# A change to a kernel

A Trainium2 kernel in Tile. Each change is traced through the code before it is run; then its result is given, and at the end why.

## The inputs

From the reference program:

~~~python
D_MODEL = 1024
BATCH = 1
SEQ = 128
DEPTH = 2
DEC_BATCH = 1
DEC_SEQ = 256
PAST_LEN = 128
GRID_W = 64
MIX_WIDTH = D_MODEL
A_WIDTH = MIX_WIDTH // 2
A_HEADS = 4
A_V_DIM = A_WIDTH // A_HEADS
A_QK_DIM = A_V_DIM // 2
B_WIDTH = MIX_WIDTH // 4
C_WIDTH = MIX_WIDTH - A_WIDTH - B_WIDTH
C_GROUPS = 4
C_GROUP_DIM = C_WIDTH // C_GROUPS
CHUNK = 128
CONV_W = 3
D_FF = 4 * D_MODEL
Q_BLOCK = 128
ROPE_BASE = 10000.0
ROPE_AXIS_DIM = A_QK_DIM // 2
IN_WIDTH = 3 * A_WIDTH + 3 * B_WIDTH + 2 * C_WIDTH
EPS = 1e-6
kernel_name = 'hybrid_diffattn_conv_chunkmlp_prefix_dit'
_drawn_inputs = setup_inputs
def setup_inputs(seed: int = 0) -> dict:
    key = jax.random.key(seed)
    ks = jax.random.split(key, 24)
    n = lambda k, s, sc: jax.random.normal(k, s, jnp.float32) * sc
    return {
        'x_prompt': n(ks[0], (BATCH, SEQ, D_MODEL), 1.0),
        'x_sample': n(ks[1], (DEC_BATCH, DEC_SEQ, D_MODEL), 1.0),
        'cache_k': n(ks[2], (DEC_BATCH, DEPTH, PAST_LEN, A_HEADS, 2 * A_QK_DIM), 1.0),
        'cache_v': n(ks[3], (DEC_BATCH, DEPTH, PAST_LEN, A_HEADS, A_V_DIM), 1.0),
        'c': n(ks[4], (DEC_BATCH, D_MODEL), 1.0),
        'c_ctx': n(ks[5], (D_MODEL,), 1.0),
        'w_mod': n(ks[6], (DEPTH, D_MODEL, 6 * D_MODEL), 0.5 * D_MODEL ** -0.5),
        'b_mod': n(ks[7], (DEPTH, 6 * D_MODEL), 0.02),
        'norm_mix': 1.0 + n(ks[8], (DEPTH, D_MODEL), 0.02),
        'norm_mlp': 1.0 + n(ks[9], (DEPTH, D_MODEL), 0.02),
        'w_in': n(ks[10], (DEPTH, D_MODEL, IN_WIDTH), D_MODEL ** -0.5),
        'lam_q1': n(ks[11], (DEPTH, A_QK_DIM), 0.1),
        'lam_k1': n(ks[12], (DEPTH, A_QK_DIM), 0.1),
        'lam_q2': n(ks[13], (DEPTH, A_QK_DIM), 0.1),
        'lam_k2': n(ks[14], (DEPTH, A_QK_DIM), 0.1),
        'subln': 1.0 + n(ks[15], (DEPTH, A_V_DIM), 0.02),
        'conv_w': n(ks[16], (DEPTH, CONV_W, B_WIDTH), CONV_W ** -0.5),
        'conv_b': n(ks[17], (DEPTH, B_WIDTH), 0.02),
        'w_s': n(ks[18], (DEPTH, C_GROUPS, CHUNK, CHUNK), CHUNK ** -0.5),
        'b_s': 1.0 + n(ks[19], (DEPTH, C_GROUPS, CHUNK), 0.02),
        'w_out': n(ks[20], (DEPTH, MIX_WIDTH, D_MODEL), MIX_WIDTH ** -0.5),
        'w_up': n(ks[21], (DEPTH, D_MODEL, D_FF), D_MODEL ** -0.5),
        'w_down': n(ks[22], (DEPTH, D_FF, D_MODEL), D_FF ** -0.5),
        'norm_final': 1.0 + n(ks[23], (D_MODEL,), 0.02),
    }
def setup_inputs(seed=0):
    import zlib
    import numpy as np
    out = dict(_drawn_inputs(seed))
    spreads = {}
    factors = {'norm_mix': 2.843,
     'norm_mlp': 4.576,
     'lam_q1': 6.32,
     'lam_k1': 6.1,
     'lam_q2': 7.442,
     'lam_k2': 8.0,
     'subln': 64.0,
     'conv_b': 24.869,
     'b_s': 25.344,
     'norm_final': 8.447,
     'cache_k': 8.0,
     'cache_v': 8.0}
    for name, (base, spread) in spreads.items():
        noise = np.random.default_rng([zlib.crc32(name.encode()), seed]).standard_normal(out[name].shape)
        drawn = base * np.exp(spread * noise) if base else spread * noise
        out[name] = __import__('jax').numpy.asarray(drawn.astype(out[name].dtype))
    for name, factor in factors.items():
        out[name] = (out[name] * factor).astype(out[name].dtype)
    return out
~~~

## The kernel

This version passes the check below.

~~~python
import heapq
import math
from contextlib import ExitStack
import concourse.bass as bass
import concourse.tile as tile
from concourse import mybir
from concourse._compat import with_exitstack
F32 = mybir.dt.float32
F32R = mybir.dt.float32r
AF = mybir.ActivationFunctionType
ALU = mybir.AluOpType
AX = mybir.AxisListType
P = 128
DM = 1024
KT = DM // P
DEPTH = 2
TP = 128
TS = 256
T = TP + TS
NH = 4
GRID_W = 64
EPS = 1e-6
FT = 4 * DM // P
HALF = FT // 2
NPRE = (3, 2)
PARTS = 4
WAIT = {
    "sums_up": (8, 7),
    "sums_down": (5, 0),
    "hid0": (1, 1),
    "hid1": (3, 3),
    "later": (4, 4),
    "later2": (4, 6),
    "spread": (2, 0),
    "final": (4, 3, 3, 3),
    "rstd": (3, 9),
    "at0": (1, 1),
    "at1": (2, 1),
    "at2": (3, 3),
    "at3": (2, 2),
    "at4": (5, 5),
    "at5": (1, 3),
    "at6": (4, 2),
    "at7": (2, 2),
    "at8": (2, 2),
    "at9": (2, 2),
    "at10": (3, 4),
    "at11": (1, 1),
    "at12": (1, 1),
    "k0": (1, 1),
    "k1": (5, 5),
    "k2": (1, 3),
    "q0": (1, 1),
    "q1": (5, 6),
    "q2": (1, 2),
    "fh0": (14, 14),
    "fh1": (2, 5),
    "fh2": (2, 2),
    "fh3": (5, 5),
    "cv0": (1, 3),
    "cv1": (2, 2),
    "cv2": (2, 3),
    "cm0": (1, 1),
    "sy": (2, 2),
    "normed": (3, 3),
    "wait_normed": (1, 12),
    "mix": (4, 4),
    "heads": (4, 1),
    "mods": (5, 0),
    "mods0": (2, 0),
    "sums": (7, 0),
    "sums0": (58, 0),
    "unit0": (24, 24),
    "head": (24, 24),
    "late": (0, 5),
    "unit": (8, 8),
}
GROUPS = ((0, 0, TP), (1, TP, T))
S_BMOD, S_NMIX, S_NMLP, S_SUBLN, S_CW, S_CB = 0, 48, 56, 64, 65, 71
S_LAYER = 73
S_FINAL = DEPTH * S_LAYER
S_ALL = S_FINAL + KT
Q0, K0, V0, GB0, GC0, XI0, U0, VS0 = 0, 512, 1024, 1536, 1792, 2048, 2304, 2560
TE = T + 2
@with_exitstack
def dit_kernel(ctx, tc, xT, cT, wmod, wmodT, wall, ck, cv, ws, lam, bs_in, small, rope, ident_in, yT, kT_out, v_out):
    nc = tc.nc
    const = ctx.enter_context(tc.tile_pool(name="const", bufs=1))
    wpool = ctx.enter_context(tc.tile_pool(name="wpool", bufs=1))
    work = ctx.enter_context(tc.tile_pool(name="work", bufs=2))
    ps = ctx.enter_context(tc.tile_pool(name="ps", bufs=1, space=bass.MemoryType.PSUM))
    ET = mybir.EngineType
    ctx.enter_context(tc.manual_schedule(engines={ET.PE, ET.Activation, ET.DVE, ET.Pool}))
    mm = nc.tensor.matmul
    ahead = wpool.tile([P, 1024], F32, tag="raw", name="raw", bufs=6)
    nc.sync.dma_start(ahead, wmod[0, 0])
    c_sb = const.tile([P, KT, 2], F32, name="c_sb")
    nc.sync.dma_start(c_sb, cT)
    ident = const.tile([P, P], F32, name="ident")
    x = const.tile([P, KT, T], F32, name="x")
    sm = const.tile([P, S_ALL], F32, name="sm")
    bs = const.tile([P, DEPTH, 2, P], F32, name="bs")
    rp = const.tile([P, 2, TS], F32, name="rp")
    ones_d = const.tile([P, P], F32, name="ones_d")
    nc.vector.memset(ones_d, 1.0 / DM)
    sel = const.tile([P, 2], F32, name="sel")
    sh = const.tile([P, KT, 32], F32, name="sh")
    nc.vector.memset(sh, 0.0)
    nc.scalar.preload_act_table_set("natural_log_exp_and_others")
    sct = const.tile([P, KT, 32], F32, name="sct")
    nc.vector.memset(sct, 0.0)
    se = const.tile([P, KT, 2], F32, name="se")
    nc.scalar.activation(se, c_sb, AF.Exp, scale=-1.0)
    nc.vector.tensor_scalar_add(se, se, 1.0)
    nc.vector.reciprocal(se, se)
    nc.vector.tensor_mul(sct[:, :, 0:2], c_sb, se)
    queue = []
    clock = [0, 0]
    def start(gen, delay=0):
        clock[1] += 1
        heapq.heappush(queue, (clock[0] + delay, clock[1], gen))
    def step():
        _, _, gen = heapq.heappop(queue)
        wait = next(gen, None)
        if wait is not None:
            start(gen, wait)
    def go(gen):
        wait = next(gen, None)
        if wait is not None:
            start(gen, wait)
    def tick(n=1):
        for _ in range(n):
            clock[0] += 1
            while queue and queue[0][0] <= clock[0]:
                step()
    def drain():
        while queue:
            clock[0] = max(clock[0], queue[0][0])
            step()
    def once(f, *args):
        f(*args)
        yield from ()
    def steps(gen, n, every):
        for i in range(n):
            next(gen, None)
            if i < n - 1:
                yield every
    ready = []
    state = {"chunk": 0}
    def raw_chunk(src):
        r = wpool.tile([P, 1024], F32, tag="raw", name="raw", bufs=6)
        nc.sync.dma_start(r, src)
        return r
    def refill(r=None):
        i = state["chunk"]
        if i == wall.shape[0]:
            return
        state["chunk"] = i + 1
        if r is None:
            r = raw_chunk(wall[i])
        hi = wpool.tile([P, 1024], F32R, tag="whi", name="whi", bufs=4)
        lo = wpool.tile([P, 1024], F32R, tag="wlo", name="wlo", bufs=4)
        ready.append((hi, lo))
        nc.scalar.copy(hi, r)
        yield 2
        nc.vector.tensor_sub(lo, r, hi.bitcast(F32))
    def chunk():
        return ready.pop(0)
    def acc_tile(name="acc"):
        return ps.tile([P, 512], F32, tag="acc", name=name, bufs=4)
    def misc_tile(name="misc"):
        return ps.tile([P, 512], F32, tag="misc", name=name, bufs=3)
    def temp(name):
        return work.tile([P, T], F32, name=name, tag="tA", bufs=4)
    def mm3(out, w, a, wsl, asl, first, last):
        (wh, wl), (ah, al) = w, a
        mm(out, wh[wsl], ah[asl], start=first, stop=False)
        mm(out, wh[wsl], al[asl], start=False, stop=False)
        mm(out, wl[wsl], ah[asl], start=False, stop=last)
    modv = [const.tile([P, 6, KT, 2], F32, name=f"modv{d}") for d in range(DEPTH)]
    amix = [const.tile([P, KT, 2], F32, name=f"amix{d}") for d in range(DEPTH)]
    amlp = [const.tile([P, KT, 2], F32, name=f"amlp{d}") for d in range(DEPTH)]
    def mod_done(d, v, base, dts=slice(0, KT)):
        def column(o):
            c = sm[:, d * S_LAYER + o + dts.start : d * S_LAYER + o + dts.stop]
            return c.unsqueeze(2).to_broadcast([P, dts.stop - dts.start, 2])
        nc.vector.tensor_add(modv[d][:, v, dts], base[:, dts], column(S_BMOD + v * KT))
        if v in (1, 4):
            nc.vector.scalar_tensor_tensor(
                (amix if v == 1 else amlp)[d][:, dts],
                modv[d][:, v, dts],
                1.0,
                column(S_NMIX if v == 1 else S_NMLP),
                ALU.add,
                ALU.mult,
            )
    def mod_products():
        for i, (d, v) in enumerate(MOD_PE):
            pm = ps.tile([P, 256], F32, tag="mod", name="pm", bufs=1)
            tr = work.tile([P, KT, 32], F32, name="tr", tag="rtmp", bufs=1)
            n = per = PARTS if i == 0 else 1
            width = 256 // n
            for f in range(n):
                own = slice(f * width, f * width + width)
                for q in range(KT // per):
                    w = ahead if (i, f, q) == (0, 0, 0) else raw_chunk(wmod[i, f * KT // per + q])
                    for k in range(per):
                        kt = q * per + k
                        for j in range(4):
                            mm(
                                pm[32 * j : 32 * j + 32, own],
                                sct[:, kt, :],
                                w[:, (4 * k + j) * width : (4 * k + j + 1) * width],
                                start=(kt == 0),
                                stop=(kt == KT - 1),
                            )
                    yield
                dts = slice(f * KT // n, (f + 1) * KT // n)
                nc.vector.transpose(tr[:, dts].rearrange("p a b -> p (a b)"), pm[:, own])
                mod_done(d, v, tr[:, :, 0:2], dts)
                yield
    hh = const.tile([P, KT, TE], F32R, name="hh")
    hl = const.tile([P, KT, TE], F32R, name="hl")
    cb = const.tile([P, 2, DM], F32, name="cb")
    rows = const.tile([P, 256], F32R, name="rows")
    pick = const.tile([P, 4, 2], F32R, name="pick")
    def spread_silu():
        part = work.tile([P, 2, KT, 32], F32, name="part", tag="e")
        hr = work.tile([P, KT, 2], F32R, name="hr", bufs=1)
        nc.gpsimd.memset(part[:, 0], 0.0)
        nc.scalar.copy(hr, sct[:, :, 0:2])
        nc.vector.tensor_copy(part[:, 0, :, 0:2], hr.bitcast(F32))
        nc.vector.tensor_sub(part[:, 0, :, 2:4], sct[:, :, 0:2], hr.bitcast(F32))
        nc.vector.transpose(*(part[:, i].rearrange("p a b -> p (a b)") for i in (1, 0)))
        nc.scalar.copy(rows, part[:, 1].rearrange("p a b -> p (a b)"))
        ident4 = ident.rearrange("p (j g) -> p j g", j=4)
        nc.vector.tensor_add(pick, ident4[:, :, 0:2], ident4[:, :, 2:4])
        nc.vector.reduce_sum(sel, ident.rearrange("p (j g) -> p g j", j=4)[:, 0:2], axis=AX.X)
        yield
        for g in range(2):
            out = cb[:, g].rearrange("p (k j c) -> p j k c", k=KT, j=4)
            for j in (0, 2):
                pb = misc_tile("pb")
                for i in range(2):
                    mm(pb[:, 256 * i : 256 * i + 256], pick[:, j + i, g : g + 1].to_broadcast([P, P]), rows, start=True, stop=True)
                nc.scalar.copy(out[:, j : j + 2], pb.rearrange("p (j k c) -> p j k c", j=2, k=KT))
                yield
    def mod_sums():
        for i, (d, v) in enumerate(MOD_DVE):
            mr = work.tile([P, KT, 2], F32, name="mr", bufs=2)
            for dt in range(KT):
                w = raw_chunk(wmodT[i, dt])
                for g in range(2):
                    junk = work.tile([P, DM], mybir.dt.bfloat16, name="junk", bufs=1)
                    nc.vector.scalar_tensor_tensor(
                        junk, w, 1.0, cb[:, g], ALU.mult, ALU.mult, accum_out=mr[:, dt, g : g + 1]
                    )
                    if (dt, g) == (KT - 1, 1):
                        mod_done(d, v, mr)
                    yield
    products = mod_products()
    sums = mod_sums()
    stat = {}
    def stat_tile(dt, eng=nc.gpsimd):
        sq = temp("sq")
        nc.scalar.activation(sq, x[:, dt, :], AF.Square)
        if dt == 0:
            stat["sq0"] = sq
        elif dt == 1:
            stat["acc"] = work.tile([P, T], F32, name="sacc", bufs=1)
            nc.vector.scalar_tensor_tensor(stat["acc"], stat["sq0"], 8.0 * EPS, sq, ALU.add, ALU.add)
        else:
            eng.tensor_add(stat["acc"], stat["acc"], sq)
    def rsqrt_refined(y, a, ms):
        nc.vector.tensor_mul(a, y, y)
        nc.vector.scalar_tensor_tensor(a, a, -0.5, ms, ALU.mult, ALU.mult)
        nc.vector.scalar_tensor_tensor(y, a, 1.5, y, ALU.add, ALU.mult)
    def rstd_of_x():
        pm = misc_tile("pstat")
        mm(pm[:, 0:T], ones_d, stat["acc"], start=True, stop=True)
        y = stat["rstd"] = work.tile([P, T], F32, name="rstd", bufs=1)
        yield 2
        nc.scalar.activation(y, pm[:, 0:T], AF.Ln)
        nc.scalar.activation(y, y, AF.Exp, scale=-0.5)
        yield 2
        a = work.tile([P, T], F32, name="rtmp", tag="rtmp", bufs=1)
        rsqrt_refined(y, a, pm[:, 0:T])
    def normed(scale, shift, every):
        def times(dt):
            t = temp("t")
            for g, a, b in GROUPS:
                nc.vector.scalar_tensor_tensor(
                    t[:, a:b], x[:, dt, a:b], scale[:, dt, g : g + 1], stat["rstd"][:, a:b], ALU.mult, ALU.mult
                )
            return t
        t = times(0)
        for dt in range(KT):
            for g, a, b in GROUPS:
                nc.scalar.activation(hh[:, dt, a:b], t[:, a:b], AF.Identity, bias=shift[:, dt, g : g + 1])
            ahead = times(dt + 1) if dt + 1 < KT else None
            for g, a, b in GROUPS:
                nc.vector.scalar_tensor_tensor(
                    hl[:, dt, a:b], t[:, a:b], shift[:, dt, g : g + 1], hh[:, dt, a:b].bitcast(F32),
                    ALU.add, ALU.subtract,
                )
            t = ahead
            if dt + 1 < KT:
                yield every
    def scaled_high(dt, scale):
        for g, a, b in GROUPS:
            nc.scalar.activation(hh[:, dt, a:b], x[:, dt, a:b], AF.Identity, scale=scale[:, dt, g : g + 1])
    def scaled_low(dt, scale):
        for g, a, b in GROUPS:
            nc.vector.scalar_tensor_tensor(
                hl[:, dt, a:b], x[:, dt, a:b], scale[:, dt, g : g + 1], hh[:, dt, a:b].bitcast(F32),
                ALU.mult, ALU.subtract,
            )
    def shift_columns(shift):
        nc.scalar.copy(hh[:, :, T:TE], shift)
        nc.vector.tensor_sub(hl[:, :, T:TE], shift, hh[:, :, T:TE].bitcast(F32))
    def residual(dt, pacc, gate):
        for g, a, b in GROUPS:
            nc.vector.scalar_tensor_tensor(
                x[:, dt, a:b], pacc[:, a:b], gate[:, dt, g : g + 1], x[:, dt, a:b], ALU.mult, ALU.add
            )
    def final_scale(dt, cols=slice(0, T)):
        xs = x[:, dt, cols]
        nc.scalar.activation(xs, xs, AF.Identity, scale=sm[:, S_FINAL + dt : S_FINAL + dt + 1])
    def finish_x(dt, pacc, gate, scale, last=False):
        residual(dt, pacc, gate)
        if scale is not None:
            yield 1
            scaled_high(dt, scale)
            yield 1
            scaled_low(dt, scale)
            stat_tile(dt)
        elif last:
            yield 1
            stat_tile(dt)
            final_scale(dt)
    def proj_tiles(a, n=1, cols=T, name="acc", order=tuple(range(KT)), later=0, make=acc_tile):
        w = [chunk() for _ in range(n)]
        pt = [make(name) for _ in range(n)]
        for i0, kt in enumerate(order):
            for i in range(n):
                mm3(pt[i][:, 0:cols], w[i], a, (slice(None), slice(kt * P, kt * P + P)),
                    (slice(None), kt, slice(0, cols)), i0 == 0, i0 == KT - 1)
                tick()
        for _ in range(n):
            start(refill(), later) if later else go(refill())
        return pt if n > 1 else pt[0]
    def proj_tokens(a, width):
        n = 512 // width
        acc = [acc_tile("nat") for _ in range(-(-3 // n))]
        out = [acc[i // n][:, i % n * width : (i % n + 1) * width] for i in range(3)]
        per = 1024 // width
        for c in range(KT // per):
            wh, wl = chunk()
            for i in range(per):
                kt = c * per + i
                cols = slice(i * width, i * width + width)
                for tt in range(T // P):
                    ah = a[0][:, kt, tt * P : tt * P + P]
                    al = a[1][:, kt, tt * P : tt * P + P]
                    o = out[tt]
                    mm(o, ah, wh[:, cols], start=(kt == 0 and tt % n == 0), stop=False)
                    mm(o, ah, wl[:, cols], start=False, stop=False)
                    mm(o, al, wh[:, cols], start=False, stop=(kt == KT - 1 and (tt % n == n - 1 or tt == 2)))
                    if width == 512 or tt < 2:
                        tick(1 if tt < 2 else 2)
            go(refill())
        return out
    def shift_products(raws, bias, t0, t1):
        n = t1 - t0
        pb = misc_tile("psh")
        for r in range(2):
            for j in range(4):
                kt = 4 * r + j
                mm(pb[32 * j : 32 * j + 32, 0 : n * P], sh[:, kt, :], raws[:, t0:t1, kt * P : kt * P + P],
                   start=(r == 0), stop=(r == 1))
        yield 2
        sb = work.tile([P, 512], F32, name="shb", tag="e")
        nc.scalar.copy(sb[:, 0 : n * P], pb[:, 0 : n * P])
        yield 2
        po = misc_tile("psb")
        for i in range(n):
            mm(po[:, 2 * i : 2 * i + 2], sb[:, i * P : i * P + P], sel, start=True, stop=True)
        yield 2
        nc.vector.tensor_copy(bias[:, t0:t1], po[:, 0 : 2 * n].rearrange("p (i g) -> p i g", g=2))
    z = const.tile([P, T + 3], F32, name="z")
    nc.gpsimd.memset(z, 0.0)
    ZSEG = ((0, TP, 1), (TP, T, 2))
    KSEG = ((0, 0, TP, 0), (1, TP, T, 2 * TP))
    neg_lam = const.tile([P, DEPTH], F32, name="neg_lam")
    subg = const.tile([P, DEPTH], F32, name="subg")
    def lambdas(d):
        li = 0.8 - 0.6 * math.exp(-0.3 * d)
        lv = work.tile([P, 4, 64], F32, name="lv", tag="e")
        nc.sync.dma_start(lv, lam[d])
        yield 2
        pr = work.tile([P, 2, 64], F32, name="lpr", bufs=1)
        nc.vector.tensor_mul(pr, lv[:, 0::2, :], lv[:, 1::2, :])
        s2 = work.tile([P, 2], F32, name="ls", bufs=1)
        nc.vector.reduce_sum(s2, pr, axis=AX.X)
        nc.scalar.activation(s2, s2, AF.Exp)
        yield 1
        nc.vector.tensor_sub(neg_lam[:, d : d + 1], s2[:, 1:2], s2[:, 0:1])
        nc.vector.tensor_scalar_add(neg_lam[:, d : d + 1], neg_lam[:, d : d + 1], -li)
        s = d * S_LAYER + S_SUBLN
        nc.vector.tensor_scalar_mul(subg[:, d : d + 1], sm[:, s : s + 1], 1.0 - li)
    for d in range(DEPTH):
        lay = d * S_LAYER
        wt = {name: waits[d] for name, waits in WAIT.items() if len(waits) == DEPTH}
        a = (hh, hl)
        bias = work.tile([P, 2 * NPRE[d], 2], F32, name=f"bias{d}", bufs=1)
        def evict(i):
            h = i // 2
            if i % 2 == 0:
                for g, s0, s1, off in KSEG:
                    nc.vector.tensor_mul(k_t[:, h, off : off + s1 - s0], pre[i][:, s0:s1], stat["rstd"][:, s0:s1])
            else:
                nc.vector.scalar_tensor_tensor(
                    q_t[:, h], pre[i][:, 0:T], 0.125, stat["rstd"], ALU.mult, ALU.mult
                )
        def mixer_tiles():
            mix = wpool.tile([P, HALF * T], F32, tag="hidL", name="mix")
            return (
                mix[:, 0:1152].rearrange("p (h t) -> p h t", h=3),
                mix[:, 1152:2688].rearrange("p (h t) -> p h t", h=3),
                mix[:, 2688:4224].rearrange("p (n c) -> p n c", n=3),
                mix[:, 4224:4736],
                mix[:, 4736:5248].rearrange("p (g t) -> p g t", g=NH),
                mix[:, 5248:6016].rearrange("p (n c) -> p n c", n=3),
            )
        if d == 0:
            raws = wpool.tile([P, 2 * NPRE[d], 1024], F32, tag="hidH", name="raws")
            w2 = [refill(raws[:, i]) for i in range(2 * NPRE[d])]
            spread = spread_silu()
            def load_raw(i):
                nc.sync.dma_start(raws[:, i], wall[i])
            def split(i):
                next(w2[i])
                next(w2[i], None)
            def scaled(dt):
                scaled_high(dt, amix[d])
                scaled_low(dt, amix[d])
            def load_x(dt):
                nc.sync.dma_start(x[:, dt], xT[:, dt])
            next(products)
            nc.sync.dma_start(sm, small)
            next(products)
            load_raw(0)
            load_x(0)
            load_x(1)
            for i in range(1, 4):
                load_raw(i)
            nc.sync.dma_start(ident, ident_in)
            next(w2[0])
            next(products)
            next(w2[0], None)
            for dt in range(2):
                scaled(dt)
            for i in range(1, 4):
                split(i)
            pre = [acc_tile("pkq") for _ in range(4)]
            w4 = [chunk() for _ in range(4)]
            def pre_step(j, kt):
                mm3(pre[j][:, 0:T], w4[j], a, (slice(None), slice(kt * P, kt * P + P)),
                    (slice(None), kt, slice(0, T)), kt == 0, kt == KT - 1)
                tick()
            for f in range(PARTS - 1):
                for s in range(8):
                    pre_step(s // 2, 2 * f + s % 2)
                    if s in ((5, 6), (0, 2), (0, 1))[f]:
                        next(products)
                for dt in (2 * f + 2, 2 * f + 3):
                    load_x(dt)
                if f == PARTS - 2:
                    for i in (4, 5):
                        load_raw(i)
                next(products)
                for dt in (2 * f + 2, 2 * f + 3):
                    scaled(dt)
                for dt in (2 * f, 2 * f + 1):
                    stat_tile(dt, eng=nc.vector)
                if f == 0:
                    next(spread)
            for dt in (KT - 2, KT - 1):
                stat_tile(dt, eng=nc.vector)
            def shifted():
                yield from steps(products, KT + 1, 2)
                nc.vector.tensor_copy(sh[:, :, 0:2], modv[0][:, 0])
                yield wt["wait_normed"]
                yield from normed(amix[d], modv[d][:, 0], wt["normed"])
            start(shifted(), 1)
            start(steps(spread, 4, 3), wt["spread"])
            start(rstd_of_x(), wt["rstd"])
            q_t, k_t, v_t, cv_t, wsT, vsn = mixer_tiles()
            for k in (4, 5):
                start(w2[k], 4 * k - 14)
            for i in range(4):
                start(once(evict, i), 10 + i)
            for j in range(4):
                for kt in (KT - 2, KT - 1):
                    pre_step(j, kt)
            for _ in range(2):
                start(refill(), wt["later2"])
            for i in (4, 5):
                pre.append(proj_tiles(a, 1, T, "pkq", later=wt["later"], make=misc_tile if i == 4 else acc_tile))
                evict(i)
        else:
            q_t, k_t, v_t, cv_t, wsT, vsn = mixer_tiles()
            start(rstd_of_x(), wt["rstd"])
            pre = proj_tiles(a, 2, TE, "pkq")
            def evict_all(i):
                nc.vector.tensor_copy(bias[:, i], pre[i][:, T:TE])
                evict(i)
            for i in range(2):
                start(once(evict_all, i), 1 + i)
            def norm_part():
                yield wt["wait_normed"]
                yield from normed(amix[d], modv[d][:, 0], wt["normed"])
            start(norm_part())
            for i in (2, 3):
                pre.append(proj_tiles(a, 1, TE, "pkq", later=wt["later"]))
                evict_all(i)
        def split_y(i, yf):
            nc.scalar.copy(y[:, 0, i], yf)
            yield wt["sy"]
            nc.vector.tensor_sub(y[:, 1, i], yf, y[:, 0, i].bitcast(F32))
        LO, HI = slice(0, 64), slice(64, 128)
        parts = {}
        def rope_apply(t):
            rt = work.tile([P, 2, TS], F32, name="rt", tag="rope", bufs=1)
            s, t1 = rt[:, 0], rt[:, 1]
            nc.vector.stream_shuffle(s, t, [(i + 16) % 32 for i in range(32)])
            nc.gpsimd.tensor_mul(t1, t, rp[:, 0])
            nc.gpsimd.tensor_mul(s, s, rp[:, 1])
            nc.gpsimd.tensor_add(t, t1, s)
        def keys(h):
            k = k_t[:, h % 3]
            nc.sync.dma_start(k[:, TP : 2 * TP], ck[d, h])
            nc.sync.dma_start(kT_out[d, h], k[:, 0:TP])
            yield wt["k0"]
            rope_apply(k[:, 2 * TP :])
            yield wt["k1"]
            kh = work.tile([P, 2, T], F32R, name="kh")
            kl = work.tile([P, T], F32R, name="kl")
            parts[h] = [kh, kl]
            for c, own in enumerate((LO, HI)):
                nc.scalar.copy(kh[own, c], k[own, TP:])
            yield wt["k2"]
            for c, (own, other) in enumerate(((LO, HI), (HI, LO))):
                nc.scalar.copy(kh[other, c], k[own, TP:])
                nc.vector.tensor_sub(kl[own], k[own, TP:], kh[own, c].bitcast(F32))
        def queries(h):
            q = q_t[:, h % 3]
            yield wt["q0"]
            rope_apply(q[:, TP:T])
            yield wt["q1"]
            qs = work.tile([P, 2, TS], F32R, name="qs")
            parts[h].append(qs)
            for c, own in enumerate((LO, HI)):
                nc.scalar.copy(qs[own, c], q[own, TP:T])
            yield wt["q2"]
            for c, (own, other) in enumerate(((LO, HI), (HI, LO))):
                nc.vector.tensor_sub(qs[other, c], q[own, TP:T], qs[own, c].bitcast(F32))
        def first_heads():
            for h in range(NPRE[d]):
                if h != 1:
                    if d == 0:
                        yield from shift_products(raws, bias, 2 * h, 2 * h + 4 - h)
                    qb = bias[:, 2 * h + 1 : 2 * h + 4 - h : 2]
                    nc.vector.tensor_scalar_mul(qb, qb, 0.125)
                if h == 2:
                    yield wt["fh0"]
                for g, s0, s1, off in KSEG:
                    kk = k_t[:, h, off : off + s1 - s0]
                    nc.scalar.activation(kk, kk, AF.Identity, bias=bias[:, 2 * h, g : g + 1])
                go(keys(h))
                yield wt["fh1"]
                for g, s0, s1, off in KSEG:
                    qq = q_t[:, h, s0:s1]
                    nc.scalar.activation(qq, qq, AF.Identity, bias=bias[:, 2 * h + 1, g : g + 1])
                yield wt["fh2"]
                go(queries(h))
                yield wt["fh3"]
        def later_heads():
            for h in range(NPRE[d], NH):
                pk = proj_tiles(a, name="pk")
                for g, s0, s1, off in KSEG:
                    nc.scalar.copy(k_t[:, h % 3, off : off + s1 - s0], pk[:, s0:s1])
                go(keys(h))
                pq = proj_tiles(a, name="pq")
                nc.scalar.mul(q_t[:, h % 3], pq[:, 0:T], 0.125)
                go(queries(h))
        at_tiles = {}
        def attention(h, u):
            nk = TP if u == 0 else T
            kh, kl, qs = parts[h]
            sc = [misc_tile("sc") for c in range(2)]
            for c in range(2):
                r = slice(64 * c, 64 * c + 64)
                if u == 0:
                    mm(sc[c][:, 0:TP], q_t[r, h % 3, 0:TP], k_t[r, h % 3, 0:TP], start=True, stop=True)
                else:
                    cols = slice((u - 1) * P, u * P)
                    mm(sc[c][:, 0:T], qs[:, c, cols], kh[:, c], start=True, stop=False)
                    mm(sc[c][:, 0:T], qs[r, c, cols], kl[r], start=False, stop=True)
            yield wt["at0"]
            nm = work.tile([P, 2], F32, name="nm")
            for c in range(2):
                nc.vector.tensor_reduce(nm[:, c : c + 1], sc[c][:, 0:nk], AX.X, ALU.max, negate=True)
            yield wt["at1"]
            e = work.tile([P, 2, T], F32, name="e", tag="e")
            s = work.tile([P, 2], F32, name="s")
            for c in range(2):
                nc.scalar.activation(
                    e[:, c, 0:nk], sc[c][:, 0:nk], AF.Exp, bias=nm[:, c : c + 1], accum_out=s[:, c : c + 1]
                )
            yield wt["at2"]
            nc.vector.reciprocal(s, s)
            nc.vector.tensor_scalar_mul(s[:, 1:2], s[:, 1:2], neg_lam[:, d : d + 1])
            nc.scalar.mul(e[:, 1, 0:nk], e[:, 1, 0:nk], s[:, 1:2])
            yield wt["at3"]
            nc.vector.scalar_tensor_tensor(e[:, 0, 0:nk], e[:, 0, 0:nk], s[:, 0:1], e[:, 1, 0:nk], ALU.mult, ALU.add)
            yield wt["at4"]
            pt = misc_tile("pt")
            for j in range(nk // P):
                nc.tensor.transpose(pt[:, j * P : j * P + P], e[:, 0, j * P : j * P + P], ident)
            yield wt["at5"]
            if u == 0:
                at_tiles[h] = (
                    work.tile([P, P], F32, name="atp"),
                    work.tile([P, 3, TS], F32, name="ats"),
                )
            atp, ats = at_tiles[h]
            if u == 0:
                nc.scalar.copy(atp, pt[:, 0:P])
            else:
                nc.scalar.copy(ats[:, :, (u - 1) * P : u * P], pt[:, 0:T].rearrange("p (j q) -> p j q", j=3))
            if u < 2:
                return
            yield wt["at6"]
            cols = slice(h * P, h * P + P)
            po = acc_tile("po")
            tiles = [(0, ((atp, v_t[:, 0, cols]),))]
            for i in range(2):
                vals = (cv_t[:, cols], v_t[:, 1, cols], v_t[:, 2, cols])
                tiles.append((i + 1, tuple((ats[:, j, i * P : i * P + P], vv) for j, vv in enumerate(vals))))
            for i, pairs in tiles:
                for j, (at, vv) in enumerate(pairs):
                    mm(po[:, i * P : i * P + P], at, vv, start=(j == 0), stop=(j == len(pairs) - 1))
            yield wt["at7"]
            o = work.tile([P, 3, P], F32, name="o", bufs=1)
            ms = work.tile([P, 3], F32, name="ms", bufs=1)
            for i in range(3):
                nc.scalar.activation(o[:, i], po[:, i * P : i * P + P], AF.Square, accum_out=ms[:, i : i + 1])
            yield wt["at8"]
            nc.vector.tensor_scalar(ms, ms, 1.0 / P, EPS, ALU.mult, ALU.add)
            r = work.tile([P, 3], F32, name="r", bufs=1)
            nc.scalar.activation(r, ms, AF.Ln)
            nc.scalar.activation(r, r, AF.Exp, scale=-0.5)
            yield wt["at9"]
            ra = work.tile([P, 3], F32, name="ra", bufs=1)
            rsqrt_refined(r, ra, ms)
            nc.vector.tensor_mul(
                o, po[:, 0:T].rearrange("p (i c) -> p i c", i=3), r.unsqueeze(2).to_broadcast([P, 3, P])
            )
            yield wt["at10"]
            pt = acc_tile("pot")
            for i in range(3):
                nc.tensor.transpose(pt[:, i * P : i * P + P], o[:, i], ident)
            yield wt["at11"]
            g = subg[:, d : d + 1]
            nc.scalar.activation(y[:, 0, h], pt[:, 0:T], AF.Identity, scale=g)
            yield wt["at12"]
            nc.vector.scalar_tensor_tensor(
                y[:, 1, h], pt[:, 0:T], g, y[:, 0, h].bitcast(F32), ALU.mult, ALU.subtract
            )
        def conv_input(ct, gc, px, cz):
            for s0, s1, off in ZSEG:
                nc.vector.tensor_mul(z[:, s0 + off : s1 + off], px[:, s0:s1], gc[:, s0:s1])
            yield wt["cv0"]
            w = lambda i: sm[:, lay + S_CW + 2 * i + ct : lay + S_CW + 2 * i + ct + 1]
            b = sm[:, lay + S_CB + ct : lay + S_CB + ct + 1]
            nc.scalar.activation(cz, z[:, 0 : T + 1], AF.Identity, bias=b, scale=w(0))
            yield wt["cv1"]
            for i in (1, 2):
                nc.vector.scalar_tensor_tensor(cz, z[:, i : T + 1 + i], w(i), cz, ALU.mult, ALU.add)
        def conv_output(ct, pb, cz):
            yf = temp("yf")
            for s0, s1, off in ZSEG:
                nc.vector.tensor_mul(yf[:, s0:s1], pb[:, s0:s1], cz[:, s0 + off - 1 : s1 + off - 1])
            yield wt["cv2"]
            yield from split_y(NH + ct, yf)
        def conv(ct):
            pg = proj_tiles(a, name="pgc")
            gc = work.tile([P, T], F32, name="gc", tag="tB", bufs=2)
            nc.scalar.copy(gc, pg[:, 0:T])
            px = proj_tiles(a, name="pxi")
            cz = work.tile([P, T + 1], F32, name="cz", tag="tB", bufs=2)
            go(conv_input(ct, gc, px, cz))
            pb = proj_tiles(a, name="pgb")
            go(conv_output(ct, pb, cz))
        def chunk_mix(ct, mx):
            pm = misc_tile("pmix")
            for g2 in range(2):
                g = 2 * ct + g2
                for i in range(3):
                    mm(pm[64 * g2 : 64 * g2 + 64, i * P : i * P + P], vsn[:, i, 64 * g : 64 * g + 64], wsT[:, g, :],
                       start=True, stop=True)
            yield wt["cm0"]
            nc.vector.tensor_add(
                mx, pm[:, 0:T].rearrange("p (a b) -> p a b", a=3),
                bs[:, d, ct].unsqueeze(1).to_broadcast([P, 3, P]),
            )
        def chunk_mlp(ct):
            mx = work.tile([P, 3, P], F32, name="mx", tag="tB", bufs=2)
            start(chunk_mix(ct, mx), wt["mix"])
            pu = proj_tiles(a, name="pu")
            yf = temp("yf")
            nc.vector.tensor_mul(yf, pu[:, 0:T], mx.rearrange("p a b -> p (a b)"))
            start(split_y(NH + 2 + ct, yf), 1)
        if d == 0:
            nc.sync.dma_start(rp, rope)
        nc.sync.dma_start(cv_t, cv[d])
        nc.sync.dma_start(wsT, ws[d])
        start(first_heads(), wt["heads"])
        if d == 0:
            nc.sync.dma_start(bs, bs_in)
            for i in range(DEPTH):
                start(lambdas(i), 4 + 4 * i)
            start(steps(products, 3 * KT + 3, wt["mods"]), wt["mods0"])
            start(steps(sums, 2 * KT, wt["sums"]), wt["sums0"])
        def units(h):
            for u in range(3):
                go(attention(h, u))
                yield wt["unit"]
        for h in range(NH):
            start(units(h), wt["unit0"] + wt["head"] * h + (wt["late"] if h > 1 else 0))
        nat = proj_tokens(a, 512)
        for i, pt in enumerate(nat):
            nc.scalar.copy(v_t[:, i, :], pt)
        nc.sync.dma_start(v_out[d], v_t[:, 0, :])
        y = wpool.tile([P, 2, KT, T], F32R, tag="hidH", name="y")
        if d == 0:
            conv(0)
        later_heads()
        for ct in range(1 - d, 2):
            conv(ct)
        nat = proj_tokens(a, 256)
        for i, pt in enumerate(nat):
            nc.scalar.copy(vsn[:, i, :], pt)
        for ct in range(2):
            chunk_mlp(ct)
        shift_columns(modv[d][:, 3])
        ya = (y[:, 0], y[:, 1])
        for i0 in range(0, KT, 2):
            outs = proj_tiles(ya, 2, T, "po2", (4, 5, 6, 0, 1, 2, 7, 3))
            for i in range(2):
                go(finish_x(i0 + i, outs[i], modv[d][:, 2], amlp[d]))
        if d == 1:
            start(steps(sums, 2 * KT, wt["sums_up"]), 2)
        for f in range(2):
            if d == 0:
                start(steps(sums, 16, wt["sums_up"]), 2)
            ah = wpool.tile([P, HALF, T], F32R, tag="hidH", name="ah")
            al = wpool.tile([P, HALF, T], F32R, tag="hidL", name="al")
            def hidden(i, pt, wait=0):
                if wait:
                    yield wait
                r = temp("relu")
                ub = work.tile([P, 2], F32, name="ub")
                nc.vector.tensor_copy(ub, pt[:, T:TE])
                nc.vector.tensor_mul(r, pt[:, 0:T], stat["rstd"])
                yield wt["hid0"]
                for g, s0, s1 in GROUPS:
                    nc.scalar.activation(r[:, s0:s1], r[:, s0:s1], AF.Relu, bias=ub[:, g : g + 1])
                nc.scalar.activation(r, r, AF.Square)
                nc.scalar.copy(ah[:, i], r)
                yield wt["hid1"]
                nc.vector.tensor_sub(al[:, i], r, ah[:, i].bitcast(F32))
            if f == 0:
                pts = proj_tiles(a, 2, TE, "pup")
                go(rstd_of_x())
                for i, pt in enumerate(pts):
                    go(hidden(i, pt, 5 + 2 * i))
            for i in range(2 - 2 * f, HALF):
                go(hidden(i, proj_tiles(a, 1, TE, "pup")))
            last = f == 1 and d + 1 == DEPTH
            if f == 1 and not last:
                shift_columns(modv[d + 1][:, 0])
            if d == 0:
                start(steps(sums, 24, wt["sums_down"]), 2)
            def down(pt, w, c, cols):
                for k in range(8):
                    kt = c * 8 + k
                    mm3(pt[:, cols], w, (ah, al), (slice(None), slice(k * P, k * P + P)),
                        (slice(None), kt, cols), kt == 0, kt == HALF - 1)
                    tick()
            for dt in range(KT - 1 if last else KT):
                pt = acc_tile("pdn")
                for c in range(2):
                    down(pt, chunk(), c, slice(0, T))
                    go(refill())
                go(finish_x(dt, pt, modv[d][:, 5], amix[d + 1] if f == 1 and not last else None, last))
    gate = modv[DEPTH - 1][:, 5]
    y = work.tile([P, T], F32, name="rstd", bufs=1)
    newton = work.tile([P, T], F32, name="rtmp", tag="rtmp", bufs=1)
    def finish_part(dt, group, pt):
        g, a, b = group
        cols = slice(a, b)
        nc.vector.scalar_tensor_tensor(
            x[:, dt, cols], pt[:, cols], gate[:, dt, g : g + 1], x[:, dt, cols], ALU.mult, ALU.add
        )
        yield 1
        sq = temp("sq")
        nc.scalar.activation(sq[:, cols], x[:, dt, cols], AF.Square)
        yield wf[0]
        pm = misc_tile("pstat")
        mm(pm[:, cols], ones_d, stat["acc"][:, cols], start=True, stop=False)
        mm(pm[:, cols], ones_d, sq[:, cols], start=False, stop=True)
        yield wf[1]
        nc.scalar.activation(y[:, cols], pm[:, cols], AF.Ln)
        nc.scalar.activation(y[:, cols], y[:, cols], AF.Exp, scale=-0.5)
        final_scale(dt, cols)
        yield wf[2]
        rsqrt_refined(y[:, cols], newton[:, cols], pm[:, cols])
        for k in range(0, KT, 2):
            eng = nc.gpsimd if k == 4 else nc.vector
            xs = x[:, k : k + 2, cols]
            eng.tensor_mul(xs, xs, y[:, cols].unsqueeze(1).to_broadcast([P, 2, b - a]))
            nc.sync.dma_start(yT[k : k + 2, :, cols].rearrange("k p t -> p k t"), xs)
            yield wf[3]
    w = [chunk() for _ in range(2)]
    wf = WAIT["final"]
    for group in reversed(GROUPS):
        pt = acc_tile("pdn")
        for c in range(2):
            down(pt, w[c], c, slice(*group[1:]))
        go(finish_part(KT - 1, group, pt))
    drain()
MOD_PE = ((0, 1), (0, 0), (0, 2), (0, 3), (0, 4))
MOD_DVE = ((0, 5), (1, 1), (1, 0), (1, 2), (1, 3), (1, 4), (1, 5))
_OUTS = [((KT, P, T), "float32"), ((DEPTH, NH, P, TP), "float32"), ((DEPTH, TP, 512), "float32")]
def _tiles(w, cols):
    import numpy as np
    return np.ascontiguousarray(w[:, cols : cols + P].reshape(KT, P, P).transpose(1, 0, 2)).reshape(P, 1024)
def _pack(inp):
    import numpy as np
    A = {k: np.asarray(v) for k, v in inp.items()}
    xt = np.concatenate([A["x_prompt"][0], A["x_sample"][0]], 0).T
    out = {"xT": xt.reshape(KT, P, T).transpose(1, 0, 2)}
    out["cT"] = np.stack([A["c_ctx"], A["c"][0]], 1).reshape(KT, P, 2).transpose(1, 0, 2)
    wm = A["w_mod"].reshape(DEPTH, KT, P, 6, KT, 4, 32)
    mods = [wm[d, :, :, v].transpose(0, 1, 3, 2, 4).reshape(KT, P, 1024) for d, v in MOD_PE]
    d, v = MOD_PE[0]
    first = wm[d, :, :, v].reshape(KT // PARTS, PARTS, P, PARTS, KT // PARTS, 4, 32).transpose(3, 0, 2, 1, 5, 4, 6)
    mods[0] = first.reshape(KT, P, 1024)
    out["wmod"] = np.stack(mods)
    wm = A["w_mod"].reshape(DEPTH, DM, 6, KT, P)
    out["wmodT"] = np.stack([wm[d, :, v].transpose(1, 2, 0) for d, v in MOD_DVE])
    chunks = []
    for d in range(DEPTH):
        w = A["w_in"][d]
        kq = [_tiles(w, base + h * P) for h in range(NH) for base in (K0, Q0)]
        wv = w[:, V0 : V0 + 512].reshape(4, 2, P, 512).transpose(0, 2, 1, 3)
        convs = [[_tiles(w, base + ct * P) for base in (GC0, XI0, GB0)] for ct in range(2)]
        n = 2 * NPRE[d]
        chunks += kq[:n] + list(wv.reshape(4, P, 1024))
        if d == 0:
            chunks += convs[0] + kq[n:] + convs[1]
        else:
            chunks += kq[n:] + convs[0] + convs[1]
        wv = w[:, VS0 : VS0 + 256].reshape(2, 4, P, 256).transpose(0, 2, 1, 3)
        chunks += list(wv.reshape(2, P, 1024))
        for ct in range(2):
            chunks.append(_tiles(w, U0 + ct * P))
        for i in range(KT):
            chunks.append(_tiles(A["w_out"][d], i * P))
        for f in range(2):
            for i in range(HALF):
                chunks.append(_tiles(A["w_up"][d], (f * HALF + i) * P))
            for dt in range(KT):
                for c in range(2):
                    r0 = f * 2048 + c * 1024
                    chunks.append(_tiles(A["w_down"][d][r0 : r0 + 1024], dt * P))
    out["wall"] = np.stack(chunks)
    out["ck"] = A["cache_k"][0].transpose(0, 2, 3, 1)
    out["cv"] = A["cache_v"][0].reshape(DEPTH, P, 512)
    out["ws"] = A["w_s"].transpose(0, 3, 1, 2)
    small = np.zeros((P, S_ALL), np.float32)
    lam = np.stack([A[n] for n in ("lam_q1", "lam_k1", "lam_q2", "lam_k2")], 1)
    out["lam"] = np.broadcast_to(lam[:, None], (DEPTH, P, 4, 64))
    out["bs"] = np.repeat(A["b_s"].reshape(DEPTH, 2, 2, P), 64, 2).transpose(2, 0, 1, 3)
    col = lambda v: v.reshape(-1, P).T
    for d in range(DEPTH):
        o = d * S_LAYER
        small[:, o + S_BMOD : o + S_BMOD + 48] = col(A["b_mod"][d])
        small[:, o + S_NMIX : o + S_NMIX + 8] = col(A["norm_mix"][d])
        small[:, o + S_NMLP : o + S_NMLP + 8] = col(A["norm_mlp"][d])
        small[:, o + S_SUBLN] = A["subln"][d]
        small[:, o + S_CW : o + S_CW + 6] = col(A["conv_w"][d])
        small[:, o + S_CB : o + S_CB + 2] = col(A["conv_b"][d])
    small[:, S_FINAL:] = col(A["norm_final"])
    out["small"] = small
    inv = (10000.0 ** (-np.arange(0, 32, 2, dtype=np.float32) / np.float32(32))).astype(np.float32)
    tok = np.arange(TS)
    ang = np.stack([(tok // GRID_W).astype(np.float32)[None] * inv[:, None],
                    (tok % GRID_W).astype(np.float32)[None] * inv[:, None]])
    cos, sin = np.cos(ang), np.sin(ang)
    cs = np.stack([cos, cos], 1).reshape(64, TS)
    sn = np.stack([-sin, sin], 1).reshape(64, TS)
    out["rope"] = np.stack([np.tile(cs, (2, 1)), np.tile(sn, (2, 1))], 1).astype(np.float32)
    out["ident"] = np.eye(P, dtype=np.float32)
    return {k: np.ascontiguousarray(v) for k, v in out.items()}
def kernel(**inputs):
    import numpy as np
    import concourse.bacc as bacc
    from concourse.bass_utils import run_bass_kernel_spmd
    packed = _pack(inputs)
    nc = bacc.Bacc("TRN2", target_bir_lowering=False, num_devices=1)
    arrays, args = {}, []
    for name, a in packed.items():
        arrays[f"in_{name}_dram"] = a
        args.append(nc.dram_tensor(f"in_{name}_dram", a.shape, mybir.dt.from_np(a.dtype), kind="ExternalInput").ap())
    for i, (shape, dtype) in enumerate(_OUTS):
        args.append(nc.dram_tensor(f"out_{i}_dram", shape, mybir.dt.from_np(np.dtype(dtype)), kind="ExternalOutput").ap())
    with tile.TileContext(nc) as tc:
        dit_kernel(tc, *args)
    r = run_bass_kernel_spmd(nc, [arrays], core_ids=[0]).results[0]
    y = r["out_0_dram"].reshape(DM, T).T
    y_prompt = np.ascontiguousarray(y[:TP])[None]
    y_sample = np.ascontiguousarray(y[TP:])[None]
    new_k = np.ascontiguousarray(r["out_1_dram"].transpose(0, 3, 1, 2))[None]
    new_v = r["out_2_dram"].reshape(1, DEPTH, TP, NH, P)
    return y_prompt, y_sample, new_k, new_v
~~~

## The check

Each version is built for the chip and then run in the instruction-level simulator with its race detector on. The run must end, and the outputs must be finite and agree with the reference within bounds. A version can fail by a data race, a semaphore race, a deadlock, NaN or inf, wrong values, a read of memory that it has not written, or a refusal by the build. The simulator fills memory that was never written with NaN and refuses most reads of bytes that still belong to an earlier tile. Tile gives a tile its slot at its first write; tiles of one tag take their slots in the order in which the code first writes them, while other ready work may be reordered; a deadlock over slots is found when the kernel is built. The race detector takes semaphore waits and drains, with what follows from them, as order. Queue order serves between TensorE's matmuls and transposes, except in the row-tile case below; on another engine it does not order a compute instruction's write after an earlier compute instruction's read, whatever the distance. It also counts as data races, when nothing orders them, two engines on one PSUM bank and 32-partition quadrant, reads included; two matmuls from different row tiles of one tiling mode into one bank and quadrant; and two Pool instructions in which different Q7 cores both read or both write the same 16 partitions, the cores being counted from each operand's start partition. A wait on an engine's compute instruction covers its earlier compute instructions. Most reads of SBUF or PSUM bytes last written under another tensor's name are refused, padding included.

## Change 1, to the kernel above

~~~diff
--- before.py
+++ after.py
@@ -22,7 +22,7 @@
 EPS = 1e-6
 FT = 4 * DM // P
 HALF = FT // 2
-NPRE = (3, 2)
+NPRE = (3, 3)
 PARTS = 4
 WAIT = {
     "sums_up": (8, 7),
@@ -53,7 +53,7 @@
     "q0": (1, 1),
     "q1": (5, 6),
     "q2": (1, 2),
-    "fh0": (14, 14),
+    "fh0": (14, 16),
     "fh1": (2, 5),
     "fh2": (2, 2),
     "fh3": (5, 5),
@@ -63,16 +63,16 @@
     "cm0": (1, 1),
     "sy": (2, 2),
     "normed": (3, 3),
-    "wait_normed": (1, 12),
+    "wait_normed": (1, 28),
     "mix": (4, 4),
     "heads": (4, 1),
     "mods": (5, 0),
     "mods0": (2, 0),
     "sums": (7, 0),
     "sums0": (58, 0),
-    "unit0": (24, 24),
+    "unit0": (24, 17),
     "head": (24, 24),
-    "late": (0, 5),
+    "late": (0, 0),
     "unit": (8, 8),
 }
 GROUPS = ((0, 0, TP), (1, TP, T))
@@ -521,7 +521,7 @@
                 yield wt["wait_normed"]
                 yield from normed(amix[d], modv[d][:, 0], wt["normed"])
             start(norm_part())
-            for i in (2, 3):
+            for i in range(2, 2 * NPRE[d]):
                 pre.append(proj_tiles(a, 1, TE, "pkq", later=wt["later"]))
                 evict_all(i)
         def split_y(i, yf):
@@ -744,11 +744,9 @@
             nc.scalar.copy(v_t[:, i, :], pt)
         nc.sync.dma_start(v_out[d], v_t[:, 0, :])
         y = wpool.tile([P, 2, KT, T], F32R, tag="hidH", name="y")
-        if d == 0:
-            conv(0)
+        conv(0)
         later_heads()
-        for ct in range(1 - d, 2):
-            conv(ct)
+        conv(1)
         nat = proj_tokens(a, 256)
         for i, pt in enumerate(nat):
             nc.scalar.copy(vsn[:, i, :], pt)
@@ -869,10 +867,7 @@
         convs = [[_tiles(w, base + ct * P) for base in (GC0, XI0, GB0)] for ct in range(2)]
         n = 2 * NPRE[d]
         chunks += kq[:n] + list(wv.reshape(4, P, 1024))
-        if d == 0:
-            chunks += convs[0] + kq[n:] + convs[1]
-        else:
-            chunks += kq[n:] + convs[0] + convs[1]
+        chunks += convs[0] + kq[n:] + convs[1]
         wv = w[:, VS0 : VS0 + 256].reshape(2, 4, P, 256).transpose(0, 2, 1, 3)
         chunks += list(wv.reshape(2, P, 1024))
         for ct in range(2):
@@ -920,7 +915,7 @@
     import concourse.bacc as bacc
     from concourse.bass_utils import run_bass_kernel_spmd
     packed = _pack(inputs)
-    nc = bacc.Bacc("TRN2", target_bir_lowering=False, num_devices=1)
+    nc = bacc.Bacc("TRN2", target_bir_lowering=False, num_devices=1, dynamic_dma_scratch_size=4096)
     arrays, args = {}, []
     for name, a in packed.items():
         arrays[f"in_{name}_dram"] = a
~~~

### Trace

1. The hunks in order.
- `NPRE` becomes (3, 3): `bias1` grows to [P, 6, 2], and layer 1 takes six `pkq` tiles of PSUM tag "acc".
- `fh0`, `wait_normed`, `unit0` and `late` change in index 1 only. They set when layer 1 emits head 2's bias, `normed` and the attention units.
- The layer 1 pre loop covers i = 2..5.
- Layer 1 now runs conv(0), later heads, conv(1).
- `_pack` reorders layer 1's chunks.
- `Bacc` gets `dynamic_dma_scratch_size=4096`.

2. Do the chunks still match their consumers? `_pack` gives layer 1 kq[:6], four wv, convs[0], kq[6:8], convs[1], two VS, two U. The kernel pops six in the pre phase, four in `proj_tokens(a, 512)`, three in `conv(0)` (gc, xi, gb), K3 and Q3 in `later_heads`, three in `conv(1)`, two, then two. The counts are 6+4+3+2+3+2+2 on both sides, in the same order. Layer 0's order is what the old branch gave.

3. Does the weight ring run dry? Let c0 be the clock after the double projection, when `ready` holds 4. i=2 pops to 3 and starts a refill 4 ticks later. i=3 pops to 2 and the refill restores 3. i=4 and i=5 repeat this. A refill is emitted after the matmuls of the chunk whose slot it takes, so the four `whi`/`wlo` slots suffice. `lo` is emitted two ticks later, while older entries remain ahead of it in `ready`.

4. `normed` overwrites `hh` and `hl` in place, while the pre projections need the values not yet multiplied by rstd. Can it come too early? `norm_part` first runs at c0+1, yields 28, and writes dt=0 at c0+29, then dt=k at c0+29+3k. The last projection (i=5) emits kt=k before the tick to c0+25+k. So kt=0 is read before c0+25. dt=1 is written at the tick to c0+32, after kt=7 has been emitted. No pre projection sees normalized data.

The other direction is `proj_tokens`, which starts at S=c0+32 and takes 4 ticks per kt. It reads kt=k from S+4k. Writes land at S-3+3k: kt=1 at S against S+4, kt=7 at S+18 against S+28. Every read follows its write.

5. PSUM "acc", four slots. pre[0] and pre[1] are evicted at c0+1 and c0+2. pre[2] and pre[3] are evicted straight after their projections. pre[4] and pre[5] follow at c0+24 and c0+32, so their slots have emitted readers. `rstd_of_x` starts 9 ticks after the phase begins and ends at 13, before c0 at 16. The evictions therefore read a written `rstd`.

6. `bias`: `evict_all` writes indices 0..5 from columns T:TE, which `GROUPS` keeps out of `normed`. For h=0, `bias[:, 1:4:2]` scales 1 and 3. h=1 is skipped. For h=2 the slice 5:6:2 scales index 5. Each q bias is scaled exactly once, and all were written before `first_heads` at S+1. k_t and q_t have three head slots, so index 2 is in bounds.

7. Timing of `first_heads` in layer 1. Head 0: k bias and `keys` at S+1, kh at S+7, its other half at S+10. q bias is at S+6, `queries` at S+8, `qs` appended at S+15, its low part at S+17. Units of head 0 start at S+17. Is `kh, kl, qs = parts[h]` complete there? The third entry came at S+15. u=0 reads only q_t and k_t; u=1 reads `qs` at S+25.

Head 1: `keys` S+13, kh S+19 to S+22, `queries` S+20, qs S+27 to S+29, units from S+41.

Head 2: reached at S+25, waits 16, `keys` S+41, kh S+47, qs S+55 to S+57, units from S+65.

8. Head 3: `proj_tokens` ends at S+32, `conv(0)` at S+56, pk at S+64, pq at S+72. kh(3) comes at S+70 and qs(3) at S+79 to S+81. Units start at 17+72, S+89, so everything is present.

Ring reuse for bufs=2: kh(2) at S+47 takes head 0's slot, last read at S+33. kh(3) at S+70 takes head 1's slot, last read at S+57. k_t slot 0 is rewritten at S+64, after head 0's reads at S+17 or before. q_t slot 0 is rewritten at S+72, after the same reads. No tile's first write precedes the emission of the old tile's last reader.

9. With `late` zero the units are evenly 8 apart. For a unit at t, the two `sc` tiles live t to t+2 and `pt` t+12 to t+15. The next units' `sc` fall at t+8..10 and t+16..18. At most two misc tiles are live; `pmix` at S+116..117 and S+124..125 makes at most three. `e` lives t+2 to t+12; the next are at t+10 and t+18, so two slots hold. `atp`/`ats` live 15 to 33 after a head's start, with heads 24 apart: two slots. `o`, `ms`, `r`, `ra` live under 24 ticks.

10. "acc" with attention: `po` lives t+17..23 and `pot` t+27..29 for u=2. Head 2 (t=S+81) overlaps the two tiles of `proj_tokens(a, 256)`, S+96..112: three live. Head 3 (t=S+105) has `po` S+122..128 and `pot` S+132..134, beside the two output projection tiles from S+128. That stays within four.

11. Is `y` the new tile when written? It is rebound at S+32; head 0's u=2 starts at S+33 and writes y at S+61. `v_t` is copied at S+32 and read at S+50. The output projection reads head 3 last, kt index 7 at S+142; its high and low parts come at S+133 and S+134. y[7] is split at S+129..131 and read at S+140. y[6] is done at S+123.

12. The conv move: `gc` is written at S+40 and read at S+48. `cz` is written at S+51..53 and read at S+56. conv(1) rewrites z at S+88, after those reads. The two "tB" slots are free in time, `mx` at S+117 included.

13. Scratch: the Trainium skill's SBUF page ties the 16 KiB carveout to SWDGE descriptors. Every `dma_start` here is on `nc.sync`, so none uses it. The cut frees room, while `bias1` grows by 16 bytes before padding. The keyword's handling in the builder is not printed, a small residual doubt.

14. Weighing: no fault was met. The riskiest new access is i=5 reading `hh` near `normed`'s in-place overwrite, closed by `"wait_normed": (1, 28)`. The reuse of kh slots is closed by `"fh0": (14, 16)` with `"unit0": (24, 17)`. The forecast is that the version passes.

Verdict before the run: it passes the check (chance of passing: 92 in 100).

### Result

The version passed the check. It also gave the right result on a Trainium2 chip.

## Why change 1 passed

A near version deadlocked:

~~~text
DeadlockException: Deadlock detected!
Tile raw_5981 (needed by I-5982, InstDMACopy from kernel.py::152) is waiting for a slot of tag 'raw' (without tag= or offset=, a tile's tag is its name) of pool 'wpool' (bufs=6); all of that tag's slots are held by raw_5571, raw_5662, raw_5723, raw_5775, raw_5847, raw_5912.
Tile kh_5556 (needed by I-5558, InstTensorCopy from kernel.py::551) is waiting for a slot of tag 'kh' (without tag= or offset=, a tile's tag is its name) of pool 'work' (bufs=2); all of that tag's slots are held by kh_5295, kh_5474.
If the tiles on a line above must be live at the same time, raise bufs= for their tag or give some of them another tag.
[cut]
~~~

From that version to this one:

~~~diff
--- before.py
+++ after.py
@@ -54,5 +54,5 @@
     "q1": (5, 6),
     "q2": (1, 2),
-    "fh0": (14, 24),
+    "fh0": (14, 16),
     "fh1": (2, 5),
     "fh2": (2, 2),
@@ -71,7 +71,7 @@
     "sums": (7, 0),
     "sums0": (58, 0),
-    "unit0": (24, 24),
+    "unit0": (24, 17),
     "head": (24, 24),
-    "late": (0, 5),
+    "late": (0, 0),
     "unit": (8, 8),
 }
@@ -745,9 +745,7 @@
         nc.sync.dma_start(v_out[d], v_t[:, 0, :])
         y = wpool.tile([P, 2, KT, T], F32R, tag="hidH", name="y")
-        if d == 0:
-            conv(0)
+        conv(0)
         later_heads()
-        for ct in range(1 - d, 2):
-            conv(ct)
+        conv(1)
         nat = proj_tokens(a, 256)
         for i, pt in enumerate(nat):
@@ -870,8 +868,5 @@
         n = 2 * NPRE[d]
         chunks += kq[:n] + list(wv.reshape(4, P, 1024))
-        if d == 0:
-            chunks += convs[0] + kq[n:] + convs[1]
-        else:
-            chunks += kq[n:] + convs[0] + convs[1]
+        chunks += convs[0] + kq[n:] + convs[1]
         wv = w[:, VS0 : VS0 + 256].reshape(2, 4, P, 256).transpose(0, 2, 1, 3)
         chunks += list(wv.reshape(2, P, 1024))
~~~

The tightest place is tag `kh`, two slots for four heads. With S the clock at layer 1's `proj_tokens(a, 512)`, the near version called `later_heads()` at S+32: head 3's `kh` is written at S+46 into head 0's slot. Head 2, held by `"fh0": (14, 24)`, writes at S+55 and needs head 1's slot, read until unit u=2 at S+64.

The message names `kh_5556` at a `kh` copy; likely this is head 2. The likely cycle, from the code: ScalarE keeps its order, so head 1's u=1 Exp at S+58 sits behind that copy. Head 0's u=2 copy into `ats`, also at S+55, sits behind it too: TensorE keeps its order and stops at head 0's `po` at S+57, before head 1's u=2, while u=1's two `sc` and head 0's u=2 `pt` fill all three `misc` slots. The `raw` wait is likely a consequence.

Here `conv(0)` before `later_heads()` moves head 3's `kh` to S+70, and head 2's comes first at S+47. Head 0 was last read at S+33, head 1 at S+57. By count, shortening `fh0` and `unit0` alone would still leave head 2's `kh` at S+47 ahead of S+57 (not run).

The base passing kernel wrote head 3's `kh` at S+62, also before S+64, but after the Exp at S+58 had freed both `sc` tiles. The slot rule comes from the check and the message, the clocks from the code.

The trace in hindsight. The forecast was right. Step 8 decided it: "kh(2) at S+47 takes head 0's slot, last read at S+33", and kh(3) at S+70 against S+57; both recount correctly. The clocks of steps 4, 7, 9, 10, 11 and 12 also recount. Step 13 left open how the builder treats `dynamic_dma_scratch_size`; the pass and the correct chip run settle it for this kernel, whose DMAs are all on `nc.sync`. Step 14 named the in-place `hh` overwrite as riskiest; the near run shows that the `kh` slots were the place that broke, and step 14 listed those second, though crediting `fh0` and `unit0` rather than the move of `conv(0)`.

To carry over. When projections or heads are reordered around clocked attention work, list for each two-slot tag the order of first writes and the last read of the tile displaced. Where a write comes first, check whether that reader can still run without later work of the blocked engine.
